# A change to a kernel

A Trainium2 kernel in Tile for eight cores. Each change is traced through the code before it is run; then its result is given, and at the end why.

## The inputs

From the reference program:

~~~python
D_MODEL = 2048
BATCH = 1
SEQ = 512
DEPTH = 1
CHUNK = 64
Q_BLOCK = 128
SB_HEAD_DIM = 64
SB_WIDTH = D_MODEL // 2
SB_HEADS = SB_WIDTH // SB_HEAD_DIM
CONV_GROUP_DIM = 64
CONV_WIDTH = D_MODEL // 4
CONV_GROUPS = CONV_WIDTH // CONV_GROUP_DIM
CONV_KERNEL = 31
SG_HEAD_DIM = 128
SG_WIDTH = D_MODEL // 4
SG_HEADS = SG_WIDTH // SG_HEAD_DIM
SG_CHUNK = 128
D_MIX = SB_WIDTH + CONV_WIDTH + SG_WIDTH
D_IN_PROJ = 3 * SB_WIDTH + 2 * CONV_WIDTH + 2 * SG_WIDTH
D_FF = ((8 * D_MODEL // 3 + 255) // 256) * 256
FFN_CONV_KERNEL = 3
EPS = 1e-6
kernel_name = 'hybrid_sb_conformer_sgmlp_block'
_first_inputs = setup_float32
_narrow_inputs = setup_float32
~~~

The reference program's inputs, by name, type and shape, before any split over the cores:

~~~text
x: bfloat16 [1, 512, 2048]
mix_norm: bfloat16 [1, 2048]
w_in: bfloat16 [1, 2048, 5120]
conv_w: bfloat16 [1, 31, 512]
conv_b: bfloat16 [1, 512]
conv_ln_g: bfloat16 [1, 512]
conv_ln_b: bfloat16 [1, 512]
sg_v_norm: bfloat16 [1, 512]
sg_w: bfloat16 [1, 4, 128, 128]
sg_b: bfloat16 [1, 4, 128]
merge_norm: bfloat16 [1, 2048]
w_out: bfloat16 [1, 2048, 2048]
ffn_norm: bfloat16 [1, 2048]
w_gate: bfloat16 [1, 2048, 5632]
w_up: bfloat16 [1, 2048, 5632]
ffn_conv_w: bfloat16 [1, 3, 5632]
ffn_conv_b: bfloat16 [1, 5632]
w_down: bfloat16 [1, 5632, 2048]
final_norm: bfloat16 [2048]
~~~

## The kernel

This version passes the check below. Parts that the changes do not touch are left out, as marked.

~~~python
from concourse import mybir
import concourse.bass as bass
from contextlib import ExitStack
BF = mybir.dt.bfloat16
F32 = mybir.dt.float32
F32R = mybir.dt.float32r
ACT = mybir.ActivationFunctionType
ALU = mybir.AluOpType
AX = mybir.AxisListType
ET = mybir.EngineType
EPS = 1e-6
KT = 16
CH = 256
PAD = 16
def input_shard_spec():
    a = ("core_a", "core_b", "hbm")
    return {
        "w_gate": (None, None, a),
        "w_up": (None, None, a),
        "w_down": (None, a, None),
        "w_out": (None, None, a),
        "ffn_norm": (None, a),
        "ffn_conv_w": (None, None, a),
        "ffn_conv_b": (None, a),
        "conv_w": (None, None, a),
        "conv_b": (None, a),
        "conv_ln_g": (None, a),
        "conv_ln_b": (None, a),
    }
class Merge:
    LAT = 0.17
    def __init__(self, banks=8):
        self.free = {}
        self.events = {}
        self.chains = []
        self.banks = banks
    def add(self, prio, gen):
        self.chains.append([prio, len(self.chains), gen, 0.0, None, None, None])
# ... lines 39 to 98 left out
def kernel(tc, ins, outs):
    nc = tc.nc
    out = outs[0]
    V, S, T, G, SY = nc.vector, nc.scalar, nc.tensor, nc.gpsimd, nc.sync
    groups = [list(range(8))]
    S.preload_act_table_set("natural_log_exp_and_others")
    pid = nc.partition_id()
    head = pid // 2
    par = pid % 2
    with tc.sbuf_pool(name="cst", bufs=1) as cp, tc.sbuf_pool(name="wts", bufs=1) as wp, \
            tc.sbuf_pool(name="act", bufs=1) as ap, tc.sbuf_pool(name="tmp", bufs=2) as tp, \
            tc.psum_pool(name="ps", bufs=8) as pp, ExitStack() as late:
        stg = ExitStack()
        sa = stg.enter_context(tc.sbuf_pool(name="sa", bufs=1))
        late.enter_context(tc.manual_schedule(engines={ET.PE, ET.Activation, ET.DVE, ET.Pool, ET.SP}))
        def ps(name, dt=F32, n=512):
            return pp.tile([128, n], dt, name=name, tag="ps")
        x_in, w_in = ins["x"], ins["w_in"]
        xown = sa.tile([128, 1024], BF, name="xown")
        stg0 = sa.tile([16, 128], BF, name="stg0")
        stg1 = sa.tile([36, 64], BF, name="stg1")
        stg2 = sa.tile([4, 128], BF, name="stg2")
        stg3 = sa.tile([24, 128], BF, name="stg3")
        gv = cp.tile([128, 128], BF, name="gv")
        sgb = cp.tile([128, 128], BF, name="sgb")
        sgw = sa.tile([128, 128], BF, name="sgw")
        fg8 = sa.tile([8, 256], BF, name="fg8")
        r_cw, r_cb, r_lg, r_lb, r_mc, NR = 1, 0, 32, 33, 34, 35
        r_fn, r_ms, r_mg = 0, 2, 3
        G.memset(stg3[:], 0.0)
        def ld(out_, in_):
            return SY.dma_start(out=out_, in_=in_)
        def new_w(name):
            return sa.tile([128, KT, 128], BF, name=name)
        def ld_w(w, o, c, n):
            return ld(w[:, :, o:o + n], w_in[0, :, bass.ds(c, n)].rearrange("(k p) c -> p k c", p=128))
        w_cv, w_q, w_k, w_u, w_v, w_vv = (new_w(f"w{i}") for i in range(6))
        fcw, fcb = ins["ffn_conv_w"], ins["ffn_conv_b"]
        ld(stg0[:], ins["mix_norm"][0].rearrange("(k p) -> k p", p=128))
        for c in range(2):
            ld(xown[64 * c:64 * c + 64, :], x_in[0, bass.ds(pid * 32 + 256 * c, 32), :].rearrange("t (h c) -> (t h) c", h=2))
        ld(stg1[r_cw:r_cw + 31, :], ins["conv_w"][0])
        ld(stg1[r_cb:r_cb + 1, :], ins["conv_b"][0:1, :])
        ld(stg1[r_lg:r_lg + 1, :], ins["conv_ln_g"][0:1, :])
        ld_w(w_cv, 0, pid * 64 + 3072, 64)
        ld(stg1[r_lb:r_lb + 1, :], ins["conv_ln_b"][0:1, :])
        ld_w(w_cv, 64, pid * 64 + 3584, 64)
        ld(stg1[r_mc:r_mc + 1, :], ins["merge_norm"][0:1, bass.ds(pid * 64 + 1024, 64)])
        ld(stg2[r_fn:r_fn + 2, :], ins["ffn_norm"][0].rearrange("(k p) -> k p", p=128))
        ld(sgw[:], ins["sg_w"][0, bass.ds(head, 1), :, :].rearrange("o i j -> (o i) j"))
        ld(stg2[r_ms:r_ms + 1, :], ins["merge_norm"][0:1, bass.ds(pid * 128, 128)])
        ld(stg2[r_mg:r_mg + 1, :], ins["merge_norm"][0:1, bass.ds(head * 128 + 1536, 128)])
        ld_w(w_q, 0, pid * 128, 128)
        recent = []
        def bulk(out_, in_):
            d = SY.dma_start(out=out_, in_=in_)
            if len(recent) >= 2:
                tc.add_manual_dep(d.ins, recent[-2].ins.name,
                                  mybir.DependencyInfo(mybir.DependencyClass.Sync, mybir.DependencyReason.DATA),
                                  reason="bound the bulk loads in flight")
            recent.append(d)
            return d
        xo = ap.tile([128, 4, 256], BF, name="xo")
        wo_a = wp.tile([128, 8, 256], BF, name="wo_a")
        wo_b = wp.tile([128, 4, 256], BF, name="wo_b")
        wo_c = wp.tile([128, 4, 256], BF, name="wo_c")
        wo = ins["w_out"]
        wg = [wp.tile([128, KT, n], BF, name=f"wg{i}") for i, n in enumerate((384, 320))]
        wu = [wp.tile([128, KT, n], BF, name=f"wu{i}") for i, n in enumerate((384, 320))]
        def loads():
            yield ("ev", "gate")
            d = ld_w(w_k, 0, pid * 128 + 1024, 128)
            tc.add_manual_dep(d.ins, hsent[-1].ins.name,
                              mybir.DependencyInfo(mybir.DependencyClass.Sync, mybir.DependencyReason.DATA),
                              reason="the exchange of h goes first")
            ld_w(w_u, 0, head * 128 + 4096, 128)
            ld(gv[:], ins["sg_v_norm"][0:1, bass.ds(head * 128, 128)].to_broadcast([128, 128]))
            ld(sgb[:], ins["sg_b"][0, bass.ds(head, 1), :].to_broadcast([128, 128]))
            ld_w(w_v, 0, head * 128 + 4608, 128)
            ld_w(w_vv, 0, pid * 128 + 2048, 128)
            for k in range(3):
                ld(stg3[5 * k:5 * k + 5, :], fcw[0, k, 0:640].rearrange("(j p) -> j p", p=128))
            ld(stg3[15:18, 0:64], fcw[0, :, 640:704])
            ld(stg3[18:23, :], fcb[0, 0:640].rearrange("(j p) -> j p", p=128))
            bulk(xo[:], x_in[0, :, bass.ds(pid * 256, 256)].rearrange("(t p) c -> p t c", p=128))
            ld(stg3[23:24, 0:64], fcb[0:1, 640:704])
            ld(fg8[:], ins["final_norm"].rearrange("(b c) -> b c", c=256))
            bulk(wo_b[:], wo[0, 1024:1536, :].rearrange("(p f) c -> p f c", f=4))
            bulk(wo_c[:], wo[0, 1536:2048, :].rearrange("(k p) c -> p k c", p=128))
            bulk(wo_a[:], wo[0, 0:1024, :].rearrange("(k p) c -> p k c", p=128))
            for i, (c0, n) in enumerate(((0, 384), (384, 320))):
                for w, nm in ((wg, "w_gate"), (wu, "w_up")):
                    for q in range(4):
                        bulk(w[i][:, 4 * q:4 * q + 4, :],
                             ins[nm][0, 512 * q:512 * q + 512, c0:c0 + n].rearrange("(k p) c -> p k c", p=128))
            yield ("set", "loads")
        ident = cp.tile([128, 128], BF, name="ident")
        G.memset(ident[:], 1.0)
        G.affine_select(out=ident[:], in_=ident[:], pattern=[[-1, 128]], compare_op=ALU.is_equal, fill=0.0, base=0, channel_multiplier=1)
        identf = cp.tile([128, 128], F32, name="identf")
        m2c = sa.tile([128, 128], F32, name="m2c")
# ... lines 200 to 202 left out
        epsc = cp.tile([128, 1], F32, name="epsc")
        G.memset(epsc[:], EPS)
        zeroc = cp.tile([128, 1], F32, name="zeroc")
        G.memset(zeroc[:], 0.0)
        m16 = cp.tile([128, 8, 16], F32, name="m16")
        own = cp.tile([128, 8], F32, name="own")
        gT = cp.tile([128, 16], F32, name="gT")
        cc_ = cp.tile([128, 28], F32, name="cc_")
        rsx = cp.tile([128, 2], F32, name="rsx")
        rs2b = [ap.tile([128, CH], F32, name=f"rs2b{c}") for c in range(2)]
        hs = [sa.tile([128, 512], BF, name=f"hs{c}") for c in range(2)]
        hsent = []
        dC0 = ap.tile([128, 8, 516], BF, name="dC0")
        cv_ = cp.tile([128, 36], F32, name="cv_")
        coef = cp.tile([128, 32], F32, name="coef")
        toep = cp.tile([128, 32, 64], BF, name="toep")
        bcen = cp.tile([128, 1], F32, name="bcen")
        sgwT = cp.tile([128, 128], BF, name="sgwT")
        fg = cp.tile([128, 256], F32, name="fg")
        fg2 = cp.tile([128, 256], F32, name="fg2")
        hTs = [ap.tile([128, 8, 512], BF, name=f"hT{c}") for c in range(2)]
        hT = [h[:].rearrange("p r (k t) -> p r k t", k=KT) for h in hTs]
        qT = [ap.tile([128, CH], BF, name=f"qT{c}") for c in range(2)]
        kT = [ap.tile([128, CH], BF, name=f"kT{c}") for c in range(2)]
        vv = [ap.tile([128, 2, 128], BF, name=f"vv{c}") for c in range(2)]
        ht = ap.tile([128, PAD + 256], BF, name="ht")
        G.memset(ht[:, 0:PAD], 0.0)
        pS = [ap.tile([128, CH], BF, name=f"pS{c}") for c in range(2)]
        pG = [ap.tile([128, 128], BF, name=f"pG{c}") for c in range(2)]
        pB = [ap.tile([64, CH], BF, name=f"pB{c}") for c in range(2)]
        dS = [ap.tile([128, 8, CH], BF, name=f"dS{c}") for c in range(2)]
        dG = [ap.tile([128, 8, 128], BF, name=f"dG{c}") for c in range(2)]
        dB = [ap.tile([128, 4, CH], BF, name=f"dB{c}") for c in range(2)]
        halo = [ap.tile([128, 6, 2], F32, name=f"halo{c}") for c in range(3)]
        G.memset(halo[0][:], 0.0)
        cstack = [None]
        cc = None
        sems = []
        def open_cc(n, dests):
            nonlocal cc, sems
            if cstack[0] is not None:
                cstack[0].close()
            cstack[0] = ExitStack()
            cc = cstack[0].enter_context(tc.collective(replica_groups=groups, sems=n, shared_outs=dests))
            sems = list(cc.sems)
        def send(out_, src, **kw):
            s = sems.pop(0)
            inc = cc.remote_dma_broadcast_einops(out_, src, remote_sem=s, **kw)
            cc.wait_inc(s, inc, acquire=[out_])
        def rsqrt_(out_, in_, tmp, scale=1.0):
            S.activation(tmp, in_, ACT.Ln, bias=epsc[0:in_.shape[0]], scale=scale)
            S.activation(out_, tmp, ACT.Exp, scale=-0.5)
        def cpy(e, out_, in_, scale=None):
            if e == "A":
                S.activation(out_, in_, ACT.Copy, scale=1.0 if scale is None else scale)
            elif scale is None:
                V.tensor_copy(out_, in_)
            else:
                V.tensor_scalar(out_, in_, scale, None, ALU.mult)
        def mf(n):
            return n / 1950.0
        def mm(n):
            return n / 1950.0
        def col(r):
            return cc_[:, r:r + 1]
        open_cc(9, [d[:] for d in hTs + dB + dG + dS + [dC0]])
        neg = cp.tile([128, 128], BF, name="neg")
        G.memset(neg[:], 0.0)
        G.affine_select(out=neg[:], in_=neg[:], pattern=[[1, 128]], compare_op=ALU.is_gt, fill=-1e38, base=0, channel_multiplier=-1)
        trif = sa.tile([128, 128], F32, name="trif")
        G.memset(trif[:], -1.0)
        G.affine_select(out=trif[:], in_=trif[:], pattern=[[-1, 128]], compare_op=ALU.is_ge, fill=0.0, base=0, channel_multiplier=1)
        tri = cp.tile([128, 128], F32R, name="tri")
        negonef = sa.tile([128, 128], F32, name="negonef")
        G.memset(negonef[:], -1.0)
        negone = cp.tile([128, 128], F32R, name="negone")
        ones = cp.tile([128, 128], BF, name="ones")
        G.memset(ones[:], 1.0)
        j128 = cp.tile([128, 128], BF, name="j128")
        G.memset(j128[:], 1.0 / 128)
        bm = cp.tile([128, 128], BF, name="bm")
# ... lines 284 to 286 left out
        cbm = sa.tile([128, 128], F32, name="cbm")
        cmat = sa.tile([128, 64], F32, name="cmat")
        m8 = cp.tile([128, 128], F32, name="m8")
# ... lines 290 to 292 left out
        sel8 = cp.tile([8, 128], BF, name="sel8")
        G.memset(sel8[:], 1.0)
        G.affine_select(out=sel8[:], in_=sel8[:], pattern=[[0, 16], [1, 8]], compare_op=ALU.is_equal, fill=0.0, base=0, channel_multiplier=-1)
        sel16 = cp.tile([8, 128], BF, name="sel16")
        G.memset(sel16[:], 1.0)
        G.affine_select(out=sel16[:], in_=sel16[:], pattern=[[1, 8], [0, 16]], compare_op=ALU.is_equal, fill=0.0, base=0, channel_multiplier=-1)
        def prep():
            yield ("at", 3.9)
            yield ("P", 0.1, 1)
            w = ps("warm", F32, 512)
            for i in range(22):
                T.matmul(w[:, 0:128], lhsT=ident[:], rhs=ident[:], start=True, stop=True, skip_group_check=True)
            yield ("free", 1)
            yield ("P", 0.1, 1)
            p = ps("gps", BF, 1024)
            T.transpose(p[:, 0:16], stg0[:], ident[0:16, 0:16])
            yield ("D", 0.1)
            V.tensor_copy(gT[:], p[:, 0:16])
            yield ("free", 1)
            yield ("set", "gT")
            yield ("D", 0.5)
            V.tensor_copy(identf[:], ident[:])
            V.tensor_tensor(cbm[:], identf[:], bm[:], ALU.subtract)
            V.tensor_tensor(cmat[:], cbm[:, 0:64], cbm[:, 64:128], ALU.add)
# ... lines 317 to 385 left out
            V.tensor_reduce(m16[:, 0, :], identf[:].rearrange("p (b t) -> p t b", t=16), AX.X, ALU.add)
            V.tensor_copy(m16[:, 1:8, :], m16[:, 0:1, :].to_broadcast([128, 7, 16]))
            V.memset(own[:], 0.0)
            V.memset(own[:, bass.ds(pid, 1)], 1.0)
            yield ("ev", "x1t3")
            for b in range(8):
                yield ("D", 0.15)
                V.tensor_scalar(dB[b // 4][:, b % 4, :], late_t["x1t"][3][:], own[:, b:b + 1], None, ALU.mult)
            yield ("set", "x1full")
        def xnorm():
            yield ("at", 3.5)
            yield ("A", 1.0)
            xn = sa.tile([128, 1024], BF, name="xn")
            S.activation(xn[:], xown[:], ACT.Square, accum_out=rsx[:, 0:1])
            yield ("P", 0.1, 1)
            p = ps("xsp")
            T.matmul(p[:, 0:1], lhsT=m2c[:], rhs=rsx[:, 0:1], start=True, stop=True)
            yield ("A", 0.4)
            rsqrt_(rsx[:, 1:2], p[:, 0:1], rsx[:, 0:1], 1.0 / 2048)
            yield ("free", 1)
            yield ("D", 0.6)
            V.tensor_scalar(xn[:], xown[:], rsx[:, 1:2], None, ALU.mult)
            yield ("ev", "gT")
            yield ("P", 1.0, 1)
            p = ps("xps", BF, 1024)
            for j in range(8):
                T.transpose(p[:, 128 * j:128 * j + 128], xn[:, 128 * j:128 * j + 128], ident[:])
            pv = p[:].rearrange("p (j c t h) -> p j c t h", j=8, c=2, h=2)
            for c in range(2):
                for h in range(2):
                    yield ("D", 0.38)
                    hsent.append(V.tensor_tensor(hs[c][:, 256 * h:256 * h + 256].rearrange("p (j t) -> p j t", j=8), pv[:, :, c, :, h],
                                                 gT[:, 8 * h:8 * h + 8].unsqueeze(2).to_broadcast([128, 8, 32]), ALU.mult))
                yield ("set", f"hs{c}")
            yield ("free", 1)
            yield ("P", 3.0, 1)
            w = ps("warm", F32, 512)
            for i in range(36):
                T.matmul(w[:, 0:128], lhsT=ident[:], rhs=ident[:], start=True, stop=True, skip_group_check=True)
            yield ("free", 1)
        def harrive(c):
            yield ("ev", f"tx_hs{c}")
            yield ("at", (15.2, 18.0)[c])
            yield ("set", f"hT{c}")
            if c:
                yield ("ev", "pu0")
            yield ("D", 0.6)
            xs = sa.tile([128, KT, 128], BF, name="xs", tag="xs")
            xs_t[c] = xs
            V.tensor_copy(xs[:].rearrange("p k (r t) -> p r k t", r=4), hT[c][:, bass.ds(par * 4, 4), :, :])
            yield ("set", f"xs{c}")
        xs_t = {}
        def acc(p, w, lhs, rhs, n, first=True):
            for k4 in range(0, KT, 4):
                yield ("P", 4 * mm(n)) if k4 else ("P", 4 * mm(n), 1 if first else 0)
                if k4 == 0 and first:
                    p.append(ps(w))
                for k in range(k4, k4 + 4):
                    T.matmul(p[0][:, 0:n] if first else p[0][:, 128:128 + n],
                             lhsT=lhs(k), rhs=rhs(k), start=k == 0, stop=k == KT - 1)
        def proj(c, w, name):
            p = []
            yield from acc(p, name, lambda k: w[:, k, :], lambda k: hT[c][:, :, k, :], CH)
            return p[0]
        def qkv(c, at):
            yield ("ev", f"hT{c}")
            yield ("at", at)
            p = yield from proj(c, w_q, "qps")
            yield ("set", f"pq{c}")
            e = yield ("X", 0.36, 0.36)
            cpy(e, qT[c][:], p[:, 0:CH], 0.125)
            yield ("free", 1)
            yield ("set", f"q{c}")
        def kproj(c, at):
            yield ("ev", f"hT{c}")
            yield ("at", at)
            p = yield from proj(c, w_k, "kps")
            yield ("set", f"pk{c}")
            e = yield ("X", 0.36, 0.36)
            cpy(e, kT[c][:], p[:, 0:CH])
            yield ("free", 1)
            yield ("set", f"k{c}")
        def vproj(c, at):
            yield ("ev", f"hT{c}")
            yield ("ev", "loads")
            yield ("at", at)
            p = yield from proj(c, w_vv, "vvps")
            yield ("set", f"pv{c}")
            e = yield ("X", 0.36, 0.36)
            vT = tp.tile([128, CH], BF, name="vT", tag="sqb", bufs=3)
            cpy(e, vT[:], p[:, 0:CH])
            yield ("free", 1)
            yield ("P", 0.2, 1)
            p = ps("vtps", BF, 1024)
            for t in range(2):
                T.transpose(p[:, 128 * t:128 * t + 128], vT[:, 128 * t:128 * t + 128], ident[:])
            e = yield ("X", 0.36, 0.36)
            cpy(e, vv[c][:].rearrange("p t d -> p (t d)"), p[:, 0:256])
            yield ("free", 1)
            yield ("set", f"v{c}")
        def att_head(c, h, st):
# ... lines 487 to 508 left out
            for b, blk in enumerate(banks):
                o = tot[b]
                yield ("D", 0.12 + o / 960)
                e1 = tp.tile([128, 512], F32, name="e1", tag="e1", bufs=6)
# ... lines 513 to 520 left out
            for b, blk in enumerate(banks):
                o = tot[b]
                yield ("D", 0.12 + o / 960)
                spt = tp.tile([128, 512], F32R, name="spt", tag="e1", bufs=6)
# ... lines 525 to 539 left out
            for b, blk in enumerate(banks):
                o = tot[b]
                yield ("A", 0.16 + o / 1400)
                w_ = tp.tile([128, 512], BF, name="w_", tag="w_", bufs=4)
# ... lines 544 to 557 left out
        def att_tail(c, st):
            yield ("ev", f"av{c}0", f"av{c}1", "cc")
            ops = st["ops"]
            yield ("A", 0.36)
            sq = tp.tile([128, CH], BF, name="asq", tag="sqb", bufs=3)
            S.activation(sq[:], ops[:, 0:CH], ACT.Square)
            yield ("P", mm(CH) + 0.1, 1)
            mps = ps("mps")
            T.matmul(mps[:, 0:CH], lhsT=bm[:], rhs=sq[:], start=True, stop=True)
            rs = tp.tile([128, CH], F32, name="ars", tag="t1", bufs=4)
            yield ("A", 0.85)
            rsqrt_(rs[:], mps[:, 0:CH], rs[:])
            yield ("D", 0.42)
            V.scalar_tensor_tensor(pS[c][:], ops[:, 0:CH], col(r_ms), rs[:], ALU.mult, ALU.mult)
            yield ("free", 2)
            yield ("set", f"pS{c}")
        def conv(c, at):
            yield ("ev", f"hT{c}")
            yield ("at", at)
            p = yield from proj(c, w_cv, "cps")
            yield ("set", f"pc{c}")
            yield ("D", 0.36)
            e = tp.tile([64, CH], F32, name="ce", tag="t1", bufs=4)
            V.tensor_scalar(e[:], p[64:128, 0:CH], -40.0, None, ALU.max)
            yield ("A", 1.25)
            S.activation(e[:], e[:], ACT.Exp, scale=-1.0)
# ... lines 584 to 586 left out
            for o in range(2):
                V.tensor_tensor(ht[64 * o:64 * o + 64, PAD + 128 * c:PAD + 128 * c + 128],
                                p[0:64, o:CH:2], e[:, o::2], ALU.mult)
            yield ("free", 1)
            yield ("ev", "toep") if c == 0 else ("ev", "conv0")
            for m4 in range(4):
                yield ("P", 4 * mm(128)) if m4 else ("P", 4 * mm(128), 1)
# ... lines 594 to 599 left out
            sq = tp.tile([128, 128], BF, name="csq", tag="csq")
# ... lines 601 to 605 left out
            rs = tp.tile([128, 128], F32, name="crs", tag="crs")
# ... lines 607 to 609 left out
            yn = tp.tile([128, 128], F32, name="cyn", tag="cyn")
            V.scalar_tensor_tensor(yn[:], y[:, 0:128], bcen[:], rs[:], ALU.add, ALU.mult)
            V.tensor_scalar(yn[:], yn[:], cv_[:, r_lg:r_lg + 1], cv_[:, r_lb:r_lb + 1], ALU.mult, ALU.add)
            e2 = tp.tile([128, 128], F32, name="ce2", tag="ce2")
# ... lines 614 to 619 left out
            yield ("D", 0.2)
            V.tensor_tensor(yn[:], yn[:], e2[:], ALU.mult)
            yield ("A", 0.2)
            sq2 = tp.tile([128, 128], BF, name="csq2", tag="csq")
            S.activation(sq2[:], yn[:], ACT.Square)
            yield ("P", 0.12, 1)
            m2 = ps("m2")
            T.matmul(m2[:, 0:128], lhsT=bm[:], rhs=sq2[:], start=True, stop=True)
            yield ("A", 0.6)
            rs2 = tp.tile([128, 128], F32, name="crs2", tag="crs")
            rsqrt_(rs2[:], m2[:, 0:128], rs2[:])
            yield ("D", 0.55)
            for o in range(2):
                V.scalar_tensor_tensor(pB[c][:, o:CH:2], yn[64 * o:64 * o + 64, :], cv_[64 * o:64 * o + 64, r_mc:r_mc + 1],
                                       rs2[64 * o:64 * o + 64, :], ALU.mult, ALU.mult)
            yield ("free", 1)
            yield ("set", f"conv{c}")
        def sgu(c, at):
            yield ("ev", f"hT{c}")
            yield ("at", at)
            yield ("ev", f"xs{c}")
            xs = xs_t[c]
            p = []
            yield from acc(p, "ups", lambda k: w_u[:, k, :], lambda k: xs[:, k, :], 128)
            yield from acc(p, "", lambda k: xs[:, k, :], lambda k: w_v[:, k, :], 128, False)
            p = p[0]
            yield ("set", f"pu{c}")
            x = p[:, 0:CH]
            g = tp.tile([128, CH], F32, name="gg", tag="gg", bufs=2)
            e = tp.tile([128, CH], F32, name="ge", tag="t1", bufs=4)
            yield ("A", 0.36)
            S.activation(g[:], x, ACT.Square)
            yield ("D", 0.75)
            V.tensor_scalar(g[:], g[:], 0.044715, 1.0, ALU.mult, ALU.add)
            V.tensor_tensor(g[:], g[:], x, ALU.mult)
            V.tensor_scalar(g[:], g[:], -25.0, None, ALU.max)
            yield ("A", 1.25)
            S.activation(e[:], g[:], ACT.Exp, scale=-1.5957691216057308)
            S.activation(e[:], e[:], ACT.Ln, bias=1.0)
            S.activation(e[:], e[:], ACT.Exp, scale=-1.0)
            yield ("D", 0.34)
            V.tensor_tensor(g[:], e[:], x, ALU.mult)
            yield ("free", 1)
            yield ("A", 0.7)
            sq = tp.tile([128, 128], BF, name="gsq", tag="gsq")
            ss = tp.tile([128, 2], F32, name="gss", tag="gss")
            S.activation(sq[:], g[:, 128:256], ACT.Square, accum_out=ss[:, 0:1])
            rsqrt_(ss[:, 1:2], ss[:, 0:1], ss[:, 0:1], 1.0 / 128)
            yield ("D", 0.26)
            vn = tp.tile([128, 128], BF, name="vn", tag="vn")
            V.scalar_tensor_tensor(vn[:], g[:, 128:256], ss[:, 1:2], gv[:], ALU.mult, ALU.mult)
            yield ("ev", "sgwT")
            yield ("P", 0.12, 1)
            mp = ps("mp")
            T.matmul(mp[:, 0:128], lhsT=vn[:], rhs=sgwT[:], start=True, stop=True)
            yield ("D", 0.5)
            y = tp.tile([128, 128], F32, name="gy", tag="gy")
            V.tensor_tensor(y[:], mp[:, 0:128], sgb[:], ALU.add)
            V.tensor_tensor(y[:], y[:], g[:, 0:128], ALU.mult)
            yield ("free", 1)
            yield ("A", 0.2)
            sq2 = tp.tile([128, 128], BF, name="gsq2", tag="gsq")
            S.activation(sq2[:], y[:], ACT.Square)
            yield ("P", 0.12, 1)
            m2 = ps("gm2")
            T.matmul(m2[:, 0:128], lhsT=j128[:], rhs=sq2[:], start=True, stop=True)
            yield ("A", 0.6)
            rs = tp.tile([128, 128], F32, name="grs", tag="crs")
            rsqrt_(rs[:], m2[:, 0:128], rs[:])
            yield ("ev", "cc")
            yield ("D", 0.26)
            V.scalar_tensor_tensor(pG[c][:], y[:], col(r_mg), rs[:], ALU.mult, ALU.mult)
            yield ("free", 1)
            yield ("set", f"sg{c}")
        late_t = {"dC": [dC0], "pC": [ap.tile([128, 516], BF, name=f"pC{c}") for c in range(2)],
                  "x1t": [ap.tile([128, 256], F32, name=f"x1t{t}") for t in range(4)],
                  "rs2b": rs2b}
        def switch():
            yield ("ev", "pq1", "pk1", "pv1", "pc1", "pu1", "loads")
            stg.close()
            sb = late.enter_context(tc.sbuf_pool(name="sb", bufs=1, reuse_waits="tile"))
            L = late_t
            L["act"] = [sb.tile([128, 6, CH], BF, name=f"act{c}") for c in range(2)]
            L["dR"] = [hTs[0][:, :, 256 * t:256 * t + 256] for t in range(2)] + [d[:] for d in dS]
            L["dO"] = [hTs[1][:, :, 256 * t:256 * t + 256] for t in range(2)]
            L["dO"] += [dC0[:, :, 256 * t:256 * t + 256] for t in range(2)]
            L["dC"].append(sb.tile([128, 8, 516], BF, name="dC1"))
            L["wgu"] = sb.tile([128, KT, 128], BF, name="wgu")
            L["pt"] = [sb.tile([128, 2048], BF, name=f"pt{t}") for t in range(2)] * 2
            L["wd"] = [sb.tile([128, 2048], BF, name=f"wd{j}") for j in range(6)]
            G.memset(L["wd"][5][64:128, :], 0.0)
            for c in range(2):
                G.memset(L["act"][c][64:128, 5, :], 0.0)
            yield ("set", "sb")
        def loads2():
            yield ("ev", "upd")
            for j in range(6):
                n = 128 if j < 5 else 64
                d = bulk(late_t["wd"][j][0:n, :], ins["w_down"][0, 128 * j:128 * j + n, :])
                if j == 0:
                    tc.add_manual_dep(d.ins, hsent[-1].ins.name,
                                      mybir.DependencyInfo(mybir.DependencyClass.Sync, mybir.DependencyReason.DATA),
                                      reason="the exchanges go first")
            yield ("set", "wd")
        def comm():
            yield ("set", "cc1")
            yield ("ev", "sb", *[f"tx_{k}{c}" for k in ("hs", "conv", "sg", "pS") for c in range(2)], "tx_pC0")
            open_cc(1, [late_t["dC"][1][:]])
            yield ("set", "cc2")
            yield ("ev", "tx_pC1", "up05", "wo11")
            open_cc(8, [dC0[:]] + [d[:] for d in hTs + dS])
            yield ("set", "cc3")
        def sender(k, kind, c):
            yield ("ev", f"cc{k}", f"{kind}{c}")
            yield ("G", 0.1)
            tx(kind, c)
            yield ("set", f"tx_{kind}{c}")
        def arrive(kind, c, lat):
            yield ("ev", f"tx_{kind}{c}")
            yield ("lat", lat)
            yield ("set", f"rx_{kind}{c}")
        def tx(kind, c):
            if kind == "hs":
                send(hTs[c][:], hs[c][:], repeat="R p f -> S p R f")
            elif kind == "conv":
                send(dB[c][:], pB[c][:], repeat="R (a b) t -> S (R a) b t", sizes={"b": 4})
            elif kind == "sg":
                send(dG[c][:], pG[c][:], repeat="R p f -> S p R f")
            elif kind == "pS":
                send(dS[c][:], pS[c][:], repeat="R p f -> S p R f")
            elif kind == "pC":
                send(late_t["dC"][c][:], late_t["pC"][c][:], repeat="R p f -> S p R f")
            elif kind == "pt3":
                if c == 0:
                    shared.append(sems.pop(0))
                shared.append(cc.remote_dma_broadcast_einops(
                    late_t["dR"][3][32 * c:32 * c + 32, :, :],
                    late_t["pt"][3][:, 512 * c:512 * c + 512].rearrange("p (b c) -> p b c", c=256),
                    remote_sem=shared[0], rearrange="R (S t) b c -> S (b t) R c", sizes={"b": 2}))
                if c == 3:
                    cc.wait_inc(shared[0], sum(shared[1:]), acquire=[late_t["dR"][3]])
            elif kind == "po" and c == 3:
                send(late_t["dO"][c], po_t[c][:], repeat="R (b t) c -> S (t b) R c", sizes={"b": 8})
            elif kind == "pt":
                send(late_t["dR"][c], late_t["pt"][c][:].rearrange("p (b c) -> p b c", c=256),
                     rearrange="R (S t) b c -> S (t b) R c")
            else:
                send(late_t["dO"][c], po_t[c][:], repeat="R p c -> S p R c")
        x1f_t, po_t, fps, shared = {}, {}, {}, []
        def wout(c):
            L = late_t
            yield ("ev", f"rx_conv{c}", f"rx_sg{c}", "loads")
            pw = []
            for m in range(2):
                cs = slice(128 * m, 128 * m + 128)
                yield ("P", 10 * mm(CH), 1)
                p = ps("wop")
                pv = p[:, 0:CH]
                pw.append(p)
                for t in range(2):
                    T.matmul(p[:, 128 * t:128 * t + 128], lhsT=xo[:, 2 * c + t, cs], rhs=ident[:],
                             start=t == 0, stop=False, skip_group_check=True)
                for f in range(4):
                    T.matmul(pv, lhsT=wo_b[:, f, cs], rhs=dB[c][:, f, :], start=False, stop=False, skip_group_check=True)
                for h in range(4):
                    T.matmul(pv, lhsT=wo_c[:, h, cs], rhs=dG[c][:, 2 * h:2 * h + 2, :],
                             start=False, stop=False, skip_group_check=True)
            yield ("ev", f"rx_pS{c}")
            for m in range(2):
                cs = slice(128 * m, 128 * m + 128)
                yield ("P", 8 * mm(CH))
                for r in range(8):
                    T.matmul(pw[m][:, 0:CH], lhsT=wo_a[:, r, cs], rhs=dS[c][:, r, :], start=False, stop=r == 7, skip_group_check=True)
                yield ("set", f"wo{c}{m}")
            yield ("lat", -0.6)
            sqs, x1f = [], []
            for m in range(2):
                yield ("A", 0.36)
                sq = tp.tile([128, CH], BF, name="wsq", tag="sqb", bufs=3)
# ... lines 799 to 809 left out
            V.tensor_copy(L["pC"][c][:, 512:514], sp[:, 0:2])
            V.tensor_tensor(L["pC"][c][:, 514:516], sp[:, 0:2], L["pC"][c][:, 512:514], ALU.subtract)
            yield ("free", 1)
            yield ("set", f"pC{c}")
            for m in range(2):
                e = yield ("X", 0.36, 0.36)
                f = tp.tile([128, CH], F32, name="x1f", tag="t1", bufs=4)
# ... lines 817 to 828 left out
        def scale(c):
            L = late_t
            yield ("ev", f"tx_pC{c}")
            yield ("lat", 4.8)
            ss = tp.tile([128, 2], F32, name="fss", tag="fss")
# ... lines 834 to 838 left out
            dg = tp.tile([128, CH], F32R, name="dg", tag="t1", bufs=4)
# ... lines 840 to 848 left out
        def wslice(w, j):
            return w[j // 3], 128 * (j % 3)
        def wgu():
            yield ("ev", "sb")
            yield ("at", 58.0)
            for o, w in ((0, wg), (64, wu)):
                yield ("D", 0.6)
                V.tensor_copy(late_t["wgu"][:, :, o:o + 64], w[1][:, :, 256:320])
            yield ("set", "wgu")
        def up_pe(c):
            L = late_t
            yield ("ev", f"tx_pC{c}")
            yield ("lat", 4.6)
            def hk(k):
                return L["dC"][c][:, k // 2, 256 * (k % 2):256 * (k % 2) + 256]
            for j in range(6):
# ... lines 865 to 881 left out
        def up_post(c):
            L = late_t
            yield ("ev", f"rs2b{c}", "cf", "sb")
            for j in range(6):
# ... lines 886 to 892 left out
                gs = tp.tile([128, 2 + CH], F32, name="gs", tag="gs", bufs=3)
# ... lines 894 to 901 left out
                cv = tp.tile([128, CH], F32, name="cv", tag="cv", bufs=2)
# ... lines 903 to 907 left out
                u = tp.tile([128, CH], F32, name="fu", tag="fu", bufs=2)
# ... lines 909 to 926 left out
        def down(t):
            L = late_t
# ... lines 929 to 946 left out
        def down_post(t):
            L = late_t
# ... lines 949 to 967 left out
        def final(t):
            L = late_t
            yield ("ev", f"tx_pt{t}" if t < 3 else "tx_pt33")
            yield ("lat", 3.5 if t < 3 else 2.6)
            if t < 3:
                p = tp.tile([128, 256], F32, name="rsum", tag="fu", bufs=2)
# ... lines 974 to 982 left out
            sq = tp.tile([128, 256], BF, name="osq", tag="sqb", bufs=3)
            ss = tp.tile([128, 2], F32, name="oss", tag="oss")
# ... lines 985 to 991 left out
            po = tp.tile([128, 256], BF, name="po", tag="po")
            po_t[t] = po
            yield ("D", 0.4)
            V.scalar_tensor_tensor(po[:], p[:, 0:256], ss[:, 1:2], (fg if t < 3 else fg2)[:], ALU.mult, ALU.mult)
            yield ("free", 1 if t < 3 else 2)
            yield ("set", f"po{t}")
            yield ("ev", f"tx_po{t}")
# ... lines 999 to 1003 left out
            yield ("set", f"st{t}")
        mg = Merge()
        mg.add(0, prep())
        mg.add(0, xnorm())
        for c in range(2):
            st = {}
            pr = 3 + 10 * c
            mg.add(pr - 1, harrive(c))
            mg.add(pr, conv(c, 9.4))
            mg.add(pr, qkv(c, 12.3))
            mg.add(pr, kproj(c, 21.7))
            mg.add(pr, sgu(c, 27.9))
            mg.add(pr, vproj(c, 30.8))
            for h in range(2):
                mg.add(pr, att_head(c, h, st))
            mg.add(pr, att_tail(c, st))
        mg.add(0, comm())
        for k, kind, cs in ((1, "hs", (0, 1)), (1, "conv", (0, 1)), (1, "sg", (0, 1)), (1, "pS", (0, 1)), (1, "pC", (0,)), (2, "pC", (1,)),
                            (3, "pt", (0, 1, 2)), (3, "pt3", range(4)), (3, "po", range(4))):
            for c in cs:
                mg.add(0, sender(k, kind, c))
        for c in range(2):
            for kind, lat in (("conv", 3.0), ("sg", 3.0), ("pS", 3.8)):
                mg.add(0, arrive(kind, c, lat))
        mg.add(0, loads())
        mg.add(0, loads2())
        mg.add(0, switch())
        mg.add(2, wout(0))
        mg.add(12, wout(1))
        mg.add(20, wgu())
        for c in range(2):
            mg.add(9, scale(c))
            mg.add(30, up_pe(c))
            mg.add(16, up_post(c))
        for t in range(4):
            mg.add(31 + t, down(t))
# ... lines 1040 to 1045 left out
~~~

## The check

Each version is built for the chip and then run in the instruction-level simulator with its race detector on. The run must end, and the outputs must be finite and agree with the reference within bounds. A version can fail by a data race, a semaphore race, a deadlock, NaN or inf, wrong values, a read of memory that it has not written, or a refusal by the build. The simulator fills memory that was never written with NaN and refuses most reads of bytes that still belong to an earlier tile. Tile gives a tile its slot at its first write; tiles of one tag take their slots in the order in which the code first writes them, while other ready work may be reordered; a deadlock over slots is found when the kernel is built.

## Change 1, to the kernel above

~~~diff
--- before.py
+++ after.py
@@ -15,6 +15,7 @@
 def input_shard_spec():
     a = ("core_a", "core_b", "hbm")
     return {
+        "x": (None, a, None),
         "w_gate": (None, None, a),
         "w_up": (None, None, a),
         "w_down": (None, a, None),
@@ -115,6 +116,7 @@
             return pp.tile([128, n], dt, name=name, tag="ps")
         x_in, w_in = ins["x"], ins["w_in"]
         xown = sa.tile([128, 1024], BF, name="xown")
+        xt = sa.tile([64, 8, 256], BF, name="xt")
         stg0 = sa.tile([16, 128], BF, name="stg0")
         stg1 = sa.tile([36, 64], BF, name="stg1")
         stg2 = sa.tile([4, 128], BF, name="stg2")
@@ -134,9 +136,8 @@
             return ld(w[:, :, o:o + n], w_in[0, :, bass.ds(c, n)].rearrange("(k p) c -> p k c", p=128))
         w_cv, w_q, w_k, w_u, w_v, w_vv = (new_w(f"w{i}") for i in range(6))
         fcw, fcb = ins["ffn_conv_w"], ins["ffn_conv_b"]
+        ld(xown[:], x_in[0].rearrange("t (h c) -> (t h) c", h=2))
         ld(stg0[:], ins["mix_norm"][0].rearrange("(k p) -> k p", p=128))
-        for c in range(2):
-            ld(xown[64 * c:64 * c + 64, :], x_in[0, bass.ds(pid * 32 + 256 * c, 32), :].rearrange("t (h c) -> (t h) c", h=2))
         ld(stg1[r_cw:r_cw + 31, :], ins["conv_w"][0])
         ld(stg1[r_cb:r_cb + 1, :], ins["conv_b"][0:1, :])
         ld(stg1[r_lg:r_lg + 1, :], ins["conv_ln_g"][0:1, :])
@@ -158,7 +159,7 @@
                                   reason="bound the bulk loads in flight")
             recent.append(d)
             return d
-        xo = ap.tile([128, 4, 256], BF, name="xo")
+        xo = ap.tile([64, 8, 256], BF, name="xo")
         wo_a = wp.tile([128, 8, 256], BF, name="wo_a")
         wo_b = wp.tile([128, 4, 256], BF, name="wo_b")
         wo_c = wp.tile([128, 4, 256], BF, name="wo_c")
@@ -175,12 +176,13 @@
             ld(gv[:], ins["sg_v_norm"][0:1, bass.ds(head * 128, 128)].to_broadcast([128, 128]))
             ld(sgb[:], ins["sg_b"][0, bass.ds(head, 1), :].to_broadcast([128, 128]))
             ld_w(w_v, 0, head * 128 + 4608, 128)
+            ld(xt[:], x_in[0].rearrange("t (s c) -> t s c", s=8))
             ld_w(w_vv, 0, pid * 128 + 2048, 128)
+            yield ("set", "xo0")
             for k in range(3):
                 ld(stg3[5 * k:5 * k + 5, :], fcw[0, k, 0:640].rearrange("(j p) -> j p", p=128))
             ld(stg3[15:18, 0:64], fcw[0, :, 640:704])
             ld(stg3[18:23, :], fcb[0, 0:640].rearrange("(j p) -> j p", p=128))
-            bulk(xo[:], x_in[0, :, bass.ds(pid * 256, 256)].rearrange("(t p) c -> p t c", p=128))
             ld(stg3[23:24, 0:64], fcb[0:1, 640:704])
             ld(fg8[:], ins["final_norm"].rearrange("(b c) -> b c", c=256))
             bulk(wo_b[:], wo[0, 1024:1536, :].rearrange("(p f) c -> p f c", f=4))
@@ -221,7 +223,7 @@
         fg = cp.tile([128, 256], F32, name="fg")
         fg2 = cp.tile([128, 256], F32, name="fg2")
         hTs = [ap.tile([128, 8, 512], BF, name=f"hT{c}") for c in range(2)]
-        hT = [h[:].rearrange("p r (k t) -> p r k t", k=KT) for h in hTs]
+        hT = [h[:].rearrange("p r (k t) -> p r k t", k=8) for h in hTs]
         qT = [ap.tile([128, CH], BF, name=f"qT{c}") for c in range(2)]
         kT = [ap.tile([128, CH], BF, name=f"kT{c}") for c in range(2)]
         vv = [ap.tile([128, 2, 128], BF, name=f"vv{c}") for c in range(2)]
@@ -265,7 +267,7 @@
             return n / 1950.0
         def col(r):
             return cc_[:, r:r + 1]
-        open_cc(9, [d[:] for d in hTs + dB + dG + dS + [dC0]])
+        open_cc(10, [d[:] for d in [xo] + hTs + dB + dG + dS + [dC0]])
         neg = cp.tile([128, 128], BF, name="neg")
         G.memset(neg[:], 0.0)
         G.affine_select(out=neg[:], in_=neg[:], pattern=[[1, 128]], compare_op=ALU.is_gt, fill=-1e38, base=0, channel_multiplier=-1)
@@ -300,7 +302,7 @@
             yield ("at", 3.9)
             yield ("P", 0.1, 1)
             w = ps("warm", F32, 512)
-            for i in range(22):
+            for i in range(30):
                 T.matmul(w[:, 0:128], lhsT=ident[:], rhs=ident[:], start=True, stop=True, skip_group_check=True)
             yield ("free", 1)
             yield ("P", 0.1, 1)
@@ -400,43 +402,50 @@
             yield ("P", 0.1, 1)
             p = ps("xsp")
             T.matmul(p[:, 0:1], lhsT=m2c[:], rhs=rsx[:, 0:1], start=True, stop=True)
-            yield ("A", 0.4)
-            rsqrt_(rsx[:, 1:2], p[:, 0:1], rsx[:, 0:1], 1.0 / 2048)
-            yield ("free", 1)
-            yield ("D", 0.6)
-            V.tensor_scalar(xn[:], xown[:], rsx[:, 1:2], None, ALU.mult)
+            w = ps("warm", F32, 512)
+            for i in range(8):
+                T.matmul(w[:, 0:128], lhsT=ident[:], rhs=ident[:], start=True, stop=True, skip_group_check=True)
+            yield ("D", 0.8)
+            V.tensor_scalar(rsx[:, 1:2], p[:, 0:1], 2048 * EPS, -0.5, ALU.add, ALU.pow)
+            yield ("free", 1)
+            V.tensor_scalar(xn[:], xown[:], rsx[:, 1:2], 2048.0 ** 0.5, ALU.mult, ALU.mult)
             yield ("ev", "gT")
             yield ("P", 1.0, 1)
             p = ps("xps", BF, 1024)
             for j in range(8):
                 T.transpose(p[:, 128 * j:128 * j + 128], xn[:, 128 * j:128 * j + 128], ident[:])
-            pv = p[:].rearrange("p (j c t h) -> p j c t h", j=8, c=2, h=2)
-            for c in range(2):
-                for h in range(2):
+            pv = p[:].rearrange("p (j t h) -> p j t h", j=8, h=2)
+            for h in range(2):
+                for o in (0, 4):
                     yield ("D", 0.38)
-                    hsent.append(V.tensor_tensor(hs[c][:, 256 * h:256 * h + 256].rearrange("p (j t) -> p j t", j=8), pv[:, :, c, :, h],
-                                                 gT[:, 8 * h:8 * h + 8].unsqueeze(2).to_broadcast([128, 8, 32]), ALU.mult))
-                yield ("set", f"hs{c}")
+                    hsent.append(V.tensor_tensor(hs[h][:, 64 * o:64 * o + 256].rearrange("p (j t) -> p j t", j=4), pv[:, o:o + 4, :, h],
+                                                 gT[:, 8 * h + o:8 * h + o + 4].unsqueeze(2).to_broadcast([128, 4, 64]), ALU.mult))
+                yield ("set", f"hs{h}")
             yield ("free", 1)
             yield ("P", 3.0, 1)
             w = ps("warm", F32, 512)
-            for i in range(36):
+            for i in range(34):
                 T.matmul(w[:, 0:128], lhsT=ident[:], rhs=ident[:], start=True, stop=True, skip_group_check=True)
             yield ("free", 1)
-        def harrive(c):
-            yield ("ev", f"tx_hs{c}")
-            yield ("at", (15.2, 18.0)[c])
-            yield ("set", f"hT{c}")
-            if c:
-                yield ("ev", "pu0")
-            yield ("D", 0.6)
+        def harrive(h):
+            yield ("ev", f"tx_hs{h}")
+            yield ("at", (12.95, 15.9)[h])
+            yield ("set", f"hT{h}")
+        def xsel(c):
+            yield ("ev", "hT1", *(["pu0"] if c else []))
             xs = sa.tile([128, KT, 128], BF, name="xs", tag="xs")
             xs_t[c] = xs
-            V.tensor_copy(xs[:].rearrange("p k (r t) -> p r k t", r=4), hT[c][:, bass.ds(par * 4, 4), :, :])
+            for h in range(2):
+                yield ("D", 0.35)
+                V.tensor_copy(xs[:, 8 * h:8 * h + 8, :].rearrange("p k (r t) -> p r k t", r=2), hT[h][:, bass.ds(par * 2 + 4 * c, 2), :, :])
             yield ("set", f"xs{c}")
+        def hk(c, k):
+            return hT[k // 8][:, 4 * c:4 * c + 4, k % 8, :]
         xs_t = {}
         def acc(p, w, lhs, rhs, n, first=True):
             for k4 in range(0, KT, 4):
+                if k4 % 8 == 0:
+                    yield ("ev", f"hT{k4 // 8}")
                 yield ("P", 4 * mm(n)) if k4 else ("P", 4 * mm(n), 1 if first else 0)
                 if k4 == 0 and first:
                     p.append(ps(w))
@@ -445,10 +454,9 @@
                              lhsT=lhs(k), rhs=rhs(k), start=k == 0, stop=k == KT - 1)
         def proj(c, w, name):
             p = []
-            yield from acc(p, name, lambda k: w[:, k, :], lambda k: hT[c][:, :, k, :], CH)
+            yield from acc(p, name, lambda k: w[:, k, :], lambda k: hk(c, k), CH)
             return p[0]
         def qkv(c, at):
-            yield ("ev", f"hT{c}")
             yield ("at", at)
             p = yield from proj(c, w_q, "qps")
             yield ("set", f"pq{c}")
@@ -457,7 +465,6 @@
             yield ("free", 1)
             yield ("set", f"q{c}")
         def kproj(c, at):
-            yield ("ev", f"hT{c}")
             yield ("at", at)
             p = yield from proj(c, w_k, "kps")
             yield ("set", f"pk{c}")
@@ -466,7 +473,6 @@
             yield ("free", 1)
             yield ("set", f"k{c}")
         def vproj(c, at):
-            yield ("ev", f"hT{c}")
             yield ("ev", "loads")
             yield ("at", at)
             p = yield from proj(c, w_vv, "vvps")
@@ -572,7 +578,6 @@
             yield ("free", 2)
             yield ("set", f"pS{c}")
         def conv(c, at):
-            yield ("ev", f"hT{c}")
             yield ("at", at)
             p = yield from proj(c, w_cv, "cps")
             yield ("set", f"pc{c}")
@@ -635,7 +640,6 @@
             yield ("free", 1)
             yield ("set", f"conv{c}")
         def sgu(c, at):
-            yield ("ev", f"hT{c}")
             yield ("at", at)
             yield ("ev", f"xs{c}")
             xs = xs_t[c]
@@ -723,7 +727,7 @@
             yield ("set", "wd")
         def comm():
             yield ("set", "cc1")
-            yield ("ev", "sb", *[f"tx_{k}{c}" for k in ("hs", "conv", "sg", "pS") for c in range(2)], "tx_pC0")
+            yield ("ev", "sb", *[f"tx_{k}{c}" for k in ("hs", "conv", "sg", "pS") for c in range(2)], "tx_pC0", "tx_xo0")
             open_cc(1, [late_t["dC"][1][:]])
             yield ("set", "cc2")
             yield ("ev", "tx_pC1", "up05", "wo11")
@@ -741,6 +745,8 @@
         def tx(kind, c):
             if kind == "hs":
                 send(hTs[c][:], hs[c][:], repeat="R p f -> S p R f")
+            elif kind == "xo":
+                send(xo[:], xt[:], rearrange="R t S c -> S t R c")
             elif kind == "conv":
                 send(dB[c][:], pB[c][:], repeat="R (a b) t -> S (R a) b t", sizes={"b": 4})
             elif kind == "sg":
@@ -776,8 +782,8 @@
                 p = ps("wop")
                 pv = p[:, 0:CH]
                 pw.append(p)
-                for t in range(2):
-                    T.matmul(p[:, 128 * t:128 * t + 128], lhsT=xo[:, 2 * c + t, cs], rhs=ident[:],
+                for t in range(4):
+                    T.matmul(p[:, 64 * t:64 * t + 64], lhsT=xo[:, 4 * c + t, cs], rhs=ident[0:64, 0:64],
                              start=t == 0, stop=False, skip_group_check=True)
                 for f in range(4):
                     T.matmul(pv, lhsT=wo_b[:, f, cs], rhs=dB[c][:, f, :], start=False, stop=False, skip_group_check=True)
@@ -1008,7 +1014,8 @@
         for c in range(2):
             st = {}
             pr = 3 + 10 * c
-            mg.add(pr - 1, harrive(c))
+            mg.add(0, harrive(c))
+            mg.add(pr - 1, xsel(c))
             mg.add(pr, conv(c, 9.4))
             mg.add(pr, qkv(c, 12.3))
             mg.add(pr, kproj(c, 21.7))
@@ -1018,7 +1025,7 @@
                 mg.add(pr, att_head(c, h, st))
             mg.add(pr, att_tail(c, st))
         mg.add(0, comm())
-        for k, kind, cs in ((1, "hs", (0, 1)), (1, "conv", (0, 1)), (1, "sg", (0, 1)), (1, "pS", (0, 1)), (1, "pC", (0,)), (2, "pC", (1,)),
+        for k, kind, cs in ((1, "hs", (0, 1)), (1, "xo", (0,)), (1, "conv", (0, 1)), (1, "sg", (0, 1)), (1, "pS", (0, 1)), (1, "pC", (0,)), (2, "pC", (1,)),
                             (3, "pt", (0, 1, 2)), (3, "pt3", range(4)), (3, "po", range(4))):
             for c in cs:
                 mg.add(0, sender(k, kind, c))
~~~

### Trace

1. Hunks, in order.
- Spec: `x` becomes sharded on axis 1, so each core holds 64 token rows.
- `xt`, [64,8,256] BF, is new in pool `sa`.
- `xown` becomes one load of [128,1024].
- `xo` goes from [128,4,256] to [64,8,256] in pool `act`.
- `loads` gains the load of `xt` and the event `xo0`, and loses the bulk load of `xo`.
- `hT` is viewed with k=8.
- `open_cc` goes from 9 to 10 semaphores, with `xo` among the shared outputs.
- Warm matmul counts change, and `xnorm` gets a second PSUM tile and a `pow`.
- `hs` is split by channel half instead of token half.
- `harrive` is split into `harrive` and `xsel`; `hk(c, k)` is new; `hT` waits move into `acc`.
- `comm` waits for `tx_xo0`, and `tx` gains kind `xo`.
- `wout` uses four 64-row identity matmuls. Registration lines follow.

2. Token layout. `"t (h c) -> (t h) c"` on 64 rows gives 128 partitions, with row 2t+h. The former layout had 64c+2t+h, so the two halves of a token are still adjacent and `m2c` (its fill is left out) still pairs the same neighbours. The shard order agrees with pid: `w_out` has the same spec on its columns, and the old `xo` took columns `pid * 256` beside it.

3. Norm. The new scale is (sum + 2048·EPS)^-0.5 times sqrt(2048), which equals 1/sqrt(sum/2048 + EPS). One PSUM input and a [P,1] output are legal on the Vector engine. The Trainium skill does not list `pow` among the ALU operations, so this stays a small risk.

4. Uncounted bank. `yield ("P", 0.1, 1)` counts one tile, but `xsp` and `warm` are both made. Could slots run out in a cycle? At this point only prep's few tiles and these two are alive. `warm` is last touched by eight PE matmuls traced at once, so a later tile waits only for earlier PE work. `("free", 1)` returns the one counted bank. No cycle here.

5. `hs`. For h=0, o=0: columns 0:256 take pv[:, 0:4, :, 0], shape [128,4,64], with gT 0:4. For h=0, o=4: columns 256:512 with gT 4:8. For h=1, o=4: gT 12:16. Channel h·1024+128j+p is k=8h+j, so the gains match. Both halves of `hs[h]` are written before `set hs{h}`.

6. `hk`. `hT[k // 8][:, 4 * c:4 * c + 4, k % 8, :]` is four ranks by 64 tokens, 256 columns, tokens 256c onward. At k=0 it is tile 0, at k=7 slot 7 of tile 0, at k=8 slot 0 of tile 1, at k=15 slot 7 of tile 1. In `xsel` the ranks are par·2+4c and the next: par=1, c=1 gives ranks 6 and 7, tokens 384 to 511, the 128 that `par * 4` chose before. Copy shapes are [128,2,8,64] on both sides. `xs` has one slot; for c=1 the wait on `pu0` stays.

7. Event moves. `acc` takes a bank after `hT0` and then yields on `hT1`. Could the held banks starve hT1? `harrive(1)` takes no bank, and its send needs `hs1`, whose PSUM tile `xps` is already held when hs0 is made. That closes the suspicion.

8. `xo` exchange. Source rank R holds [t, S, c] for tokens 64R+t and columns 256S+c; `"R t S c -> S t R c"` gives destination S its [t, R, c]. The axis roles follow the existing `"R (S t) b c -> S (t b) R c"`. Semaphores popped in the first scope: hs 2, xo 1, conv 2, sg 2, pS 2, pC0 1, total 10. `comm` holds the scope open until `tx_xo0`. The send acquires `xo` through `acquire=[out_]`.

9. Is `xo` sent before `wout` reads it? `xo0` is set in the same generator as, and before, `loads`, which `wout` needs along with `rx_conv`. The sender of `xo` has priority 0 and depends on no projection, so it is traced long before. The G queue waits there only for the `xt` load, which does not wait for a later G send. The setter of `gate` is left out.

10. `wout` matmuls. `lhsT=xo[:, 4*c+t, cs]` is [64,128], rhs the 64×64 identity, out columns 64t. M=128, so the t=0 start clears the bank's bits in all quadrants; t=1..3 hit clear bits and overwrite; `wo_b` then accumulates. All four use the same row position, so no two distinct row tiles meet in the bank.

11. SBUF space. `xo` has half the partitions but doubles its bytes per partition: 4·256·2 = 2048 becomes 8·256·2 = 4096, and a 64-row tile still occupies those bytes on all partitions. Bytes per partition, rounded to 32:
- `cst`: small tiles 7808 plus `toep` 4096 = 11904.
- `wts`: 8192 + 2·(12288+10240) = 53248.
- `act`: xo 4096, rs2b 2048, dC0 8256, hTs 16384, q/k/vv 3072, ht 544, pS/pG/pB 2560, dS 8192, dG 4096, dB 4096, halo 192, pC 2112, x1t 4096 = 59744.
- `tmp`: sqb 1536, e1 12288, w_ 4096, t1 4096, csq 512, crs 1024, cyn 1024, ce2 1024, gg 2048, gsq 512, vn 512, gy 1024, gs 3168, cv 2048, fu 2048, po 1024, three tiny tags 192 = 38176.

12. The last pool is `sa`, then `sb` after `stg.close()`. `sb`: act 6144, dC1 8256, wgu 4096, pt 8192, wd 24576 = 51264. `sa` is about 43 KB with `xt`, so `sb` sets the peak and `xt` does not matter.

13. Total: 11904+53248+59744+38176+51264 = 214336. The Trainium skill gives 224 KiB active less 16 KiB of descriptor scratch, about 208 KiB = 212992. Before the change the total was 212288, which leaves 704 bytes. The growth of 2048 exceeds that by 1344. Tiles in left-out lines could only add. The uncertainty is the "about": were the scratch not reserved, the sum would fit in 229376.

14. Weighing. Data flow, semaphore count and event order close. The one item that does not close is the doubled `xo` in a nearly full SBUF; if the limit is the stated one, allocation of `sb` is refused on every schedule, before any run. The forecast is a build refusal for lack of space, with a pass as the main alternative if the usable size is larger.

Verdict before the run: the build refuses it (chance of passing: 40 in 100).

### Result

The version was refused by the build.

~~~text
ValueError: Not enough space for pool "sb" with 50.0625 kb per partition, max_allocated=0 in MemoryType.SB. There was 48.59375 kb per partition left
Pool allocated at kernel.py:770
~~~

## Trying a fix

Steps 11 to 13 found this: "sb" needs 50.0625 kb, their 51264 bytes, and 48.59375 kb, 49760 bytes, are left. The 1504 missing are less than the 2048 by which `xo` grew. Holding column halves on 128 partitions returns all 2048 and keeps the exchange.

~~~diff
--- before.py
+++ after.py
@@ -117,5 +117,5 @@
         x_in, w_in = ins["x"], ins["w_in"]
         xown = sa.tile([128, 1024], BF, name="xown")
-        xt = sa.tile([64, 8, 256], BF, name="xt")
+        xt = sa.tile([128, 8, 128], BF, name="xt")
         stg0 = sa.tile([16, 128], BF, name="stg0")
         stg1 = sa.tile([36, 64], BF, name="stg1")
@@ -160,5 +160,5 @@
             recent.append(d)
             return d
-        xo = ap.tile([64, 8, 256], BF, name="xo")
+        xo = ap.tile([128, 8, 128], BF, name="xo")
         wo_a = wp.tile([128, 8, 256], BF, name="wo_a")
         wo_b = wp.tile([128, 4, 256], BF, name="wo_b")
@@ -177,5 +177,7 @@
             ld(sgb[:], ins["sg_b"][0, bass.ds(head, 1), :].to_broadcast([128, 128]))
             ld_w(w_v, 0, head * 128 + 4608, 128)
-            ld(xt[:], x_in[0].rearrange("t (s c) -> t s c", s=8))
+            xh = x_in[0].rearrange("t (s b c) -> t s b c", s=8, b=2)
+            for b in range(2):
+                ld(xt[64 * b:64 * b + 64, :, :], xh[:, :, b, :])
             ld_w(w_vv, 0, pid * 128 + 2048, 128)
             yield ("set", "xo0")
@@ -784,5 +786,5 @@
                 pw.append(p)
                 for t in range(4):
-                    T.matmul(p[:, 64 * t:64 * t + 64], lhsT=xo[:, 4 * c + t, cs], rhs=ident[0:64, 0:64],
+                    T.matmul(p[:, 64 * t:64 * t + 64], lhsT=xo[:, 4 * c + t, :], rhs=ident[:, 64 * m:64 * m + 64],
                              start=t == 0, stop=False, skip_group_check=True)
                 for f in range(4):
~~~

`sb` then finds 51808 bytes for its 51264. Partition 64b+t holds column half b of token t, and `ident[:, 64 * m:64 * m + 64]` selects half m with all 128 rows, so the values stay and no row tile arises. The send keeps its axis pattern and semaphore count. The refusal came before any run, so a fault of the `xo` exchange, the `pow` or the moved `hT` waits may still be hidden; a pass is more likely. Chance of passing: 77 in 100.

The patched version stopped with an error in the simulator.

~~~text
concourse.bass_interp.WorkerFailure: Worker process crashed during simulation: 1 (exit code 1), 2 (exit code 1), 3 (exit code 1), 4 (exit code 1), 5 (exit code 1), 6 (exit code 1), 7 (exit code 1), 8 (exit code 1)
Worker 1 raised NotImplementedError: DVE TensorScalarPtr wait:S[PE_88]>=32 out=[dt.float32@rsx_177_set+1:[[2, 128], [1, 1]]] in=[dt.float32@xsp_297_set:[[512, 128], [1, 1]], 0.002048, -0.5] op0=AluOpType.add reverse0=False op1=AluOpType.pow reverse1=False apply_transpose=False is_tensor_scalar_addr=False is_scalar_tensor_tensor=False is_tensor_tensor_scan=False negate_second_output=False  update:S[DVE_88]++1 layer=timed_kernel: pow has no VectorE implementation on trn2 (neuron-cc rejects it); use GpSimd
(The other workers' errors are in this exception's `raised`, and on stderr.)
~~~

### A second try, on top of the first

The first try's cause held: the build placed "sb" and the simulation started. A second fault that the refusal had hidden now shows. Worker 1 stops at the Vector instruction that writes `rsx` from `xsp`, with 0.002048, which is 2048 * `EPS`, and -0.5: "pow has no VectorE implementation on trn2". All eight workers crashed; the other seven messages are not printed. The change set this off in `xnorm` by replacing `rsqrt_` with `ALU.pow`, the only printed use of it. The repair must supply the same inverse root on an engine that has it. GpSimd, which the message proposes, cannot access PSUM, where the sum lies, as the Trainium skill's PSUM page states. `rsqrt_` reads PSUM through the Scalar engine, and with scale 1/2048 it already includes the square-root factor, so `xn` needs one multiply.

~~~diff
--- before.py
+++ after.py
@@ -408,8 +408,9 @@
             for i in range(8):
                 T.matmul(w[:, 0:128], lhsT=ident[:], rhs=ident[:], start=True, stop=True, skip_group_check=True)
-            yield ("D", 0.8)
-            V.tensor_scalar(rsx[:, 1:2], p[:, 0:1], 2048 * EPS, -0.5, ALU.add, ALU.pow)
-            yield ("free", 1)
-            V.tensor_scalar(xn[:], xown[:], rsx[:, 1:2], 2048.0 ** 0.5, ALU.mult, ALU.mult)
+            yield ("A", 0.4)
+            rsqrt_(rsx[:, 1:2], p[:, 0:1], rsx[:, 0:1], 1.0 / 2048)
+            yield ("free", 1)
+            yield ("D", 0.6)
+            V.tensor_scalar(xn[:], xown[:], rsx[:, 1:2], None, ALU.mult)
             yield ("ev", "gT")
             yield ("P", 1.0, 1)
~~~

`rsqrt_` with these operands ran in the passing kernel, and `rsx[:, 0:1]` is rewritten only after the matmul has read it. The extra `warm` tile is used up before the new yield, so it adds no cycle over slots. The SBUF total is unchanged. The simulation stopped early, so the values and races of the `xo` exchange, of `hk` and of the half-selecting identity are still unrun; their index arithmetic closes. Chance of passing: 84 in 100.

The patched version passed the check.

The run confirms that `sb` now fits and that the shared `x`, the `xo` exchange and the half-selecting identity give right values; the patched version was not run on a chip. Both faults are cured. Given up is only the Vector form of the root: `rsqrt_` is back on the Scalar engine. `xt` now takes two loads, and each `xo` matmul contracts 128 rows, of which the identity slice selects 64. The printed lines show no further place to mend.

## Why change 1 failed

Space: a tile on 64 partitions reserves its bytes on all 128, so reshaping `xo` at the same element count doubled its cost in pool `act`, which stays open under `sb`. Before the change `xo` filled all partitions, and the kernel fitted with 544 bytes spare. The new `xt` did not matter to the refusal: it lies in `sa`, which `stg.close()` frees before `sb` is opened.

Root: the simulator's message gives the second rule, that trn2's VectorE has no `pow`. Building the instruction did not catch this; the simulator did when it came to execute it. Before the change `rsqrt_` formed the root from `Ln` and `Exp` on the Scalar engine.

On a chip. The build refuses this version, so no program exists and nothing reaches a chip.

The trace in hindsight. Steps 11 to 13 found the first fault. Step 13 is false in "leaves 704 bytes" and "exceeds that by 1344": 544 were spare before the change, and 1504 were missing after it. The printed tiles total 163072 outside `sb`; with the 49760 left that makes 212832, which is 160 below 212992. Step 13 had noted that left-out lines may hold more tiles; no printed line explains the 160. The result settles its doubt about the scratch: 229376 was not available.

Step 3 had the arithmetic of the root right, but it called `pow` "a small risk". The first try's run shows that it was a certain failure, hidden by the refusal. Step 14 is therefore false in "The one item that does not close is the doubled `xo`".

The failing version was never run. The patched version keeps the send pattern and the semaphore count of step 8, the views of step 6 and the event moves of step 7, so its pass bears those out. Step 10's 64-row matmuls were replaced.

To carry over. When a tile in a nearly full SBUF is reshaped to fewer partitions with a longer free dimension, recount its bytes per partition, since the element count can stay the same while the reservation doubles. Sum the pools that are open when each one is allocated, and leave out a pool that is closed before that. Check also that the engine has each operation that a change moves to it: a refusal for space can hide an operation that the engine lacks.
